# A change to a kernel

A Trainium2 kernel in raw Bass. Each change is traced through the code before it is run; then its result is given, and at the end why.

## The inputs

From the reference program:

~~~python
D_MODEL = 1024
BATCH = 1
SEQ = 512
DEPTH = 1
GRID_W = 64
N_Q_HEADS = 16
N_KV_HEADS = 4
HEAD_DIM = 64
ROPE_THETA = 10000.0
Q_BLOCK = 128
SSD_EXPAND = 2
D_INNER = SSD_EXPAND * D_MODEL
SSD_HEAD_DIM = 64
N_SSD_HEADS = D_INNER // SSD_HEAD_DIM
N_SSD_GROUPS = 4
D_STATE = 128
D_CONV = 5
CHUNK = 128
D_FF = 4 * D_MODEL
EPS = 1e-6
ATTN_Q_DIM = N_Q_HEADS * HEAD_DIM
ATTN_KV_DIM = N_KV_HEADS * HEAD_DIM
CONV_DIM = D_INNER + 2 * N_SSD_GROUPS * D_STATE
D_IN_PROJ = ATTN_Q_DIM + 2 * ATTN_KV_DIM + CONV_DIM + D_INNER + 2 * N_SSD_HEADS + 2 * D_MODEL
DEPTH_2 = 2
N_A = max(1, DEPTH_2 // 2)
N_B = DEPTH_2 - N_A
D_RNN = 1280
RNN_BLOCKS = 10
RNN_BW = D_RNN // RNN_BLOCKS
CONV_WIDTH = 4
LRU_C = 8.0
N_HEADS = 8
QK_NOPE = 128
QK_ROPE = 64
V_DIM = 128
KV_RANK = 256
Q_RANK = 384
ATTN_SCALE = (QK_NOPE + QK_ROPE) ** -0.5
_drawn_inputs = setup_inputs
def setup_inputs(seed=0):
    out = dict(first_inputs(seed))
    for name, value in second_inputs(seed + 1).items():
        if name != "x":
            out[name + "_2"] = value
    return out
def setup_inputs(seed=0):
    import zlib
    import numpy as np
    out = dict(_drawn_inputs(seed))
    spreads = {}
    factors = {'norm1_w': 8.0,
     'norm2_w': 5.822,
     'q_norm_w': 8.0,
     'k_norm_w': 8.0,
     'conv_b': 8.0,
     'ssd_D': 8.0,
     'ssd_norm_w': 8.0,
     'norm_a_2': 4.027,
     'b_rg_2': 8.0,
     'b_ig_2': 8.0,
     'norm_kv_2': 8.0,
     'kv_norm_2': 8.0,
     'norm_b_2': 8.0,
     'q_norm_2': 8.0,
     'final_norm_2': 2.839}
    for name, (base, spread) in spreads.items():
        noise = np.random.default_rng([zlib.crc32(name.encode()), seed]).standard_normal(out[name].shape)
        drawn = base * np.exp(spread * noise) if base else spread * noise
        out[name] = __import__('jax').numpy.asarray(drawn.astype(out[name].dtype))
    for name, factor in factors.items():
        out[name] = (out[name] * factor).astype(out[name].dtype)
    return out
~~~

## The kernel

This version passes the check below. Parts that the changes do not touch are left out, as marked.

~~~python
from contextlib import ExitStack
import concourse.bass as bass
from concourse import mybir
F32 = mybir.dt.float32
F32R = mybir.dt.float32r
BF16 = mybir.dt.bfloat16
ALU = mybir.AluOpType
ACT = mybir.ActivationFunctionType
AX = mybir.AxisListType.X
P = 128
D_MODEL, SEQ = 1024, 512
N_Q, N_KV, HD = 16, 4, 64
D_INNER, N_GROUPS, D_STATE, N_SSD = 2048, 4, 128, 32
D_FF = 4096
D_RNN, RNN_BLOCKS = 1280, 10
N_HEADS, QK_NOPE, QK_ROPE, V_DIM, KV_RANK, Q_RANK = 8, 128, 64, 128, 256, 384
# ... lines 17 to 20 left out
NCH = SEQ // P
PAIRS = D_INNER // P
# ... lines 23 to 27 left out
RT = D_RNN // P
# ... lines 29 to 53 left out
def between(i):
    g, pg = i // PPG, i % PPG
    names = []
    if i + 1 < PAIRS:
        names.append(("xs", i + 1))
    else:
        names.append(("ga", EARLY_IN_SCAN[i][0]))
    if g + 1 < N_GROUPS and pg >= 2:
        names.append(("B" if pg == 2 else "C", g + 1))
    if g:
        names += [("so", g - 1, m) for m in range(pg * KT // PPG, (pg + 1) * KT // PPG)]
    if i + 1 < PAIRS:
        names.append(("z", i + 1))
    names += [("ga", m) for m in EARLY_IN_SCAN.get(i, ())[(i + 1 == PAIRS):]]
    return names
# ... lines 69 to 159 left out
TILES, ORDER, N_SLABS = plan()
# ... lines 161 to 175 left out
CONV_AT = {n: q for q, n in enumerate(CONV)}
NORMS = ([("n1", KT), ("ssd", PAIRS)] + [(name, 1) for name in QK] + [("n2", KT), ("na", KT), ("nkv", KT), ("ckv", CKT), ("cq", CQT), ("fin", KT)])
NORM_AT, STAT_AT, _n = {}, {}, 0
for _j, (_name, _w) in enumerate(NORMS):
# ... lines 180 to 182 left out
ROOT_AT = {name: j for j, name in enumerate(TOKEN_NORMS)}
POOLED = {"ssd": PAIRS - 1, "n2": KT - 2, "na": KT - 1, "nkv": KT - 1, "fin": KT - 2}
POOL_AT, SUM_AT, SQ_USED, _p, _s = {}, {}, [], 0, 0
for _name, _w in NORMS:
    POOL_AT[_name] = _p
    for _k in range(_w):
        if _k < POOLED.get(_name, 0):
            _p += _k > 0
            SQ_USED.append(("pool", max(_p, POOL_AT[_name] + 1)))
        else:
            _s += 1
            SQ_USED.append(("pe", _s))
# ... lines 195 to 199 left out
def slab_of(name):
    return TILES[name][1] // BPS
# ... lines 202 to 207 left out
class Steps:
    def __init__(self, eng, sem):
        self.eng, self.sem, self.n = eng, sem, 0
# ... lines 211 to 213 left out
    def settle(self):
        self.eng.wait_ge(self.sem, self.n)
def build(nc, d):
    with ExitStack() as ctx:
        stack = [ctx]
        def sb(name, shape, dt=F32):
            return stack[-1].enter_context(nc.sbuf_tensor(name, shape, dt))
        def sem(name):
            return ctx.enter_context(nc.semaphore(name))
        class Arena:
            def __enter__(self):
                stack.append(ExitStack())
# ... lines 226 to 237 left out
        tbc = sb("dt_bias_and_A_log", [P, 4 * N_SSD])
# ... lines 239 to 255 left out
        with Arena():
            ga_early = sb("gates_early", [P, N_EARLY, SEQ])
            with Arena():
                piece = [sb(f"ada_piece{b}", [P, ADA_W]) for b in range(ADA_RING)]
                acc = sb("ada_acc", [P, ADA_W])
            with Arena():
# ... lines 262 to 268 stand in the diff
                CB = [sb(n, [P, SEQ]) for n in ("CB_f", "CB_b")]
                prev = sb("states", [P, 2, 3, P])
                xsF = [sb(f"x_feat{b}", [P, SEQ]) for b in range(2)]
                R2 = 2 * N_SSD
# ... lines 273 to 278 stand in the diff
                rope1 = sb("rope1_table", [P, 2, SEQ])
                kHL = [sb(f"k_hi_over_lo{g}", [P, SEQ], F32R) for g in range(N_KV)]
                kH = [sb(f"k_hi{g}", [HD + 1, SEQ], F32R) for g in range(N_KV)]
                qHH = [sb(f"q_hi_twice{b}", [P, SEQ], F32R) for b in range(Q_RING)]
# ... lines 283 to 318 left out
        bank = [ctx.enter_context(nc.psum_tensor(f"bank{i}", [P, SEQ], F32)) for i in range(8)]
        PST = bank[2]
        XT, STF, STB, YP = bank[3:7]
        M, S, OP, DEN = bank[3:5], bank[5:7], bank[7], bank[4]
# ... lines 323 to 340 left out
        hiA, hiB, hiC, hiY, hiK, hiX = (sem(f"hi_{n}") for n in "ABCYKX")
        rdyA, rdyB, rdyC, rdyY, rdyK, rdyX = (sem(f"ready_{n}") for n in "ABCYKX")
        dt_turned = sem("dt_turned")
        sp_x, sp_e = sem("softplus_arg"), sem("softplus_exp")
# ... lines 345 to 350 stand in the diff
                                                                           "CB_psum", "CB_masked"))
        m_ready, ce_ready, st_done, rec_done = sem("M_ready"), sem("CE_ready"), sem("states_psum"), sem("states_run")
        y_done, y_ev, yz_ready = sem("y_psum"), sem("y_out"), sem("y_gated")
        k_ready, q_ready, fills = sem("k_ready"), sem("q_ready"), sem("fills")
# ... lines 355 to 389 left out
        def _(sp):
# ... lines 391 to 401 left out
            whole = (N_SLABS - RAW_RING + 1) // RAW_RING * RAW_RING
# ... lines 403 to 407 left out
            for s in range(whole, N_SLABS):
# ... lines 409 to 415 left out
        def _(pool):
            def fill_attention():
                parts = [(vv[:, :, :, HD:HD + 1], 1.0)]
                parts += [(r32(kH[g][HD:HD + 1, :]), 1.0) for g in range(N_KV)]
                for n, (part, value) in enumerate(parts):
                    nc.gpsimd.memset(part, value).then_inc(fills, 1)
                    pool.wait_ge(fills, n + 1)
            def add_square(norm, k):
# ... lines 424 to 433 left out
                nc.gpsimd.tensor_tensor(sq_sum[:, :], first[:, :], sq[n % 2][:, :], ALU.add).then_inc(sq_added, 1)
            squares = {}
            for i in range(1, PAIRS - 1):
                squares.setdefault(slab_of((between(i + 1) or [("so", N_GROUPS - 1, 0)])[0]) + 4, []).append(("ssd", i))
            for norm, kind in (("n2", "wo"), ("na", "m2"), ("nkv", "oa"), ("fin", "ob")):
                for m in range(1, POOLED[norm]):
                    tile = (kind, FQ - 1, m) if kind == "m2" else (kind, 1, m) if kind == "oa" else (kind, m)
                    squares.setdefault(min((TILES[tile][1] + TILES[tile][2] - 1) // BPS + RING, N_SLABS), []).append((norm, m))
            def add_probs(h):
# ... lines 443 to 445 left out
                nc.gpsimd.tensor_tensor(den_sum[:, P:SEQ], PT2[:, 0, P:SEQ], PT2[:, 1, P:SEQ], ALU.add).then_inc(den_added, 1)
                for c in range(2, NCH):
                    pool.wait_ge(exp2, NCH * h + c + 1)
                    pool.wait_ge(den_added, (NCH - 1) * h + c - 1)
                    nc.gpsimd.tensor_tensor(den_sum[:, c * P:SEQ], den_sum[:, c * P:SEQ], PT2[:, c, c * P:SEQ], ALU.add)\
                        .then_inc(den_added, 1)
            heads = {}
            for h in range(N_HEADS):
                last = ("gh", h + 2) if 0 < h < N_HEADS - 2 else ("qn", min(h + 1, N_HEADS - 1))
                at = (TILES[last][1] + TILES[last][2] - 1) // BPS + (1 if h + 2 < N_HEADS else RAW_RING)
                heads.setdefault(min(at, N_SLABS), []).append(h)
            def rotate(name):
                j = QK_AT[name]
                pool.wait_ge(s_rope, 16)
                pool.wait_ge(swapped, j + 1)
                if j:
# ... lines 462 to 467 stand in the diff
            def low(n, done):
                b = n % RING
                pool.wait_ge(hi_done, done)
# ... lines 471 to 480 stand in the diff
                    add_probs(h)
                if s == fill_at:
                    pool.wait_ge(lo_done, s)
                    pool.wait_ge(rdyB, PAIRS)
# ... lines 485 to 493 left out
            for norm, k in squares.get(N_SLABS, ()):
                add_square(norm, k)
        @block.scalar
        def _(act):
# ... lines 498 to 500 left out
            def hi_upto(s):
                while state["hi"] <= min(s, N_SLABS - 1):
                    n = state["hi"]
                    act.wait_ge(w_in[n % RAW_RING], 16 * (n // RAW_RING + 1))
                    if n >= RING:
                        act.wait_ge(gemm_done, LAST_TILE.get(n - RING, 0) + 1)
                    A(whi[n % RING][:, :], raw[n % RAW_RING][:, :], ACT.Copy).then_inc(hi_done, 1)
                    state["hi"] += 1
            def tile_in(name):
                hi_upto(slab_of(name) + AHEAD)
                wait_tile(act, name)
            def square(norm, k, src, scale=1.0):
# ... lines 513 to 516 left out
                A(sq[n % 2][:, :], src, ACT.Square, scale=scale).then_inc(sq_ready, 1)
            def root(norm, scale):
                act.wait_ge(stat_mm, SUM_AT[norm])
                A(by_token(norm), PST[:, 0:NCH], ACT.Sqrt, bias=eps, scale=scale).then_inc(std_ready, 1)
            def keep_rows(norm, out):
                act.wait_ge(rows_ready, ROOT_AT[norm] + 1)
                A(out[:, :], PST[:, :], ACT.Copy).then_inc(rows_kept, 1)
            act.wait_ge(s_in, 64)
            act.wait_ge(vec_prep, 1)
            A(cth, col("c", 0, KT), ACT.Tanh, scale=0.5).then_inc(c_th, 1)
# ... lines 527 to 531 left out
            for k in range(KT):
                act.wait_ge(nfull, k + 1)
                A(aH[:, k, :], t[k % 2][:, :], ACT.Identity, bias=modc[:, k:k + 1]).then_inc(hiA, 1)
# ... lines 535 to 541 left out
            def gate_early(name):
                tile_in(name)
                inc_evac(A(ga_early[:, name[1], :], gb(name)[:, :], ACT.Tanh, scale=0.5), name)
            def z_act(i):
# ... lines 546 to 548 left out
                A(zth[i % 2], gb(("z", i))[:, :], ACT.Tanh, scale=0.5).then_inc(z_th, 1)
            tile_in(("dt",))
            inc_evac(A(dtF, gb(("dt",))[0:R2, :], ACT.Copy), ("dt",))
            act.wait_ge(sp_x, 1)
            A(dtw[:, :, :], dtw[:, :, :], ACT.Exp).then_inc(sp_e, 1)
            A(tbc[:, R2:2 * R2], tbc[:, R2:2 * R2], ACT.Exp).then_inc(sp_e, 1)
            act.wait_ge(lam_e, 1)
# ... lines 556 to 561 stand in the diff
            act.wait_ge(cs_sb, 1)
            act.dma_start(d["cs"], csF).then_inc(cs_dram, 16)
            conv_act(("C", 0))
            act.wait_ge(tot_e, 1)
            A(wS[:, :, :], dtw[:, :, :], ACT.Exp).then_inc(wdec, 1)
            def load_cs(i):
                src = d["cs"].rearrange("(d h) n -> d h n", d=2)[:, 2 * i:2 * i + 2, :]
                act.dma_start(csB[:, :, :].rearrange("p (d h) n -> p d h n", d=2),
                              src.partition_broadcast(P)).then_inc(csb_in, 16)
# ... lines 571 to 574 left out
            for i in range(PAIRS):
                g = i // PPG
                if i % PPG == 0:
                    act.wait_ge(bt_done, g + 1)
                    A(BT[:, :, :], STB[:, :], ACT.Copy).then_inc(bt_ev, 1)
                act.wait_ge(csb_in, 16 * (i + 1))
                if i:
                    act.wait_ge(y_done, i)
# ... lines 583 to 596 stand in the diff
                    load_cs(i + 1)
                for name in between(i):
                    if name[0] == "z":
                        z_act(i + 1)
                    elif name[0] == "ga":
                        gate_early(name)
                    elif name[0] == "so":
                        hi_upto(slab_of(name) + AHEAD)
# ... lines 605 to 607 left out
                A(bH[:, i % KT, :], t_yz[i % 2], ACT.Copy, scale=w05[:, i:i + 1]).then_inc(hiB, 1)
                square("ssd", i, t_yz[i % 2], 0.5)
            hi_upto(slab_of(("so", N_GROUPS - 1, KT - 1)) + AHEAD)
            root("ssd", 1.0 / D_INNER)
            act.wait_ge(y_done, PAIRS)
            act.wait_ge(ce_ready, PAIRS)
            act.dma_start(rope1[:, :, :], d["rope1"]).then_inc(s_rope, 16)
            def qk_copy(name):
# ... lines 616 to 620 left out
                inc_evac(A(t[j % 2][:, :], gb(name)[:, :], ACT.Copy, scale=col(name[0] + "n")), name)
            def qk_root(name):
# ... lines 623 to 629 left out
                A(out[:, :], PST[:, :], ACT.Sqrt, bias=eps).then_inc(qk_std, 1)
            def max_row(h):
                act.wait_ge(rows_done, h + 1)
                A(qL[h % Q_RING][HD:HD + 1, :], ROW[0:1, :], ACT.Copy, scale=-1.0).then_inc(row_ready, 1)
            for n, name in enumerate(QK):
                hi_upto(slab_of(name) + AHEAD)
# ... lines 636 to 640 left out
                if name == ("q", QT - 3):
                    hi_upto(slab_of(("ga", EARLY_IN_QK[name])) + AHEAD)
# ... lines 643 to 646 left out
                if n == KVT:
                    for c in range(NCH):
# ... lines 649 to 651 left out
                        inc_evac(A(vv[:, c, :, 0:HD], gb(("v", c))[:, 0:N_KV * HD].rearrange("p (g d) -> p g d", g=N_KV),
                                   ACT.Copy), ("v", c))
            def round_pair(u):
                act.wait_ge(turned, u + 1)
                A(bH[:, u, :], OT[:, :], ACT.Copy).then_inc(hiB, 1)
            qk_root(QK[-1])
            for h in range(N_Q):
                for c in range(NCH):
# ... lines 660 to 663 left out
                    if (h, c) == (0, 2):
                        gate_early(("ga", EARLY_IN_QK[QK[-1]]))
                        hi_upto(slab_of(("gs", 0)) + AHEAD)
                    A(PT[:, c, :], S[n % 2][:, :], ACT.Exp, scale=HD ** -0.5).then_inc(exp_done, 1)
# ... lines 668 to 680 left out
            for m in range(KT):
                if m >= 2:
                    act.wait_ge(mrg, m - 1)
                if m >= N_EARLY:
                    tile_in(("ga", m))
                    inc_evac(A(t[m % 2][:, :], gb(("ga", m))[:, :], ACT.Tanh, scale=0.5), ("ga", m))
                tile_in(("gs", m))
                inc_evac(A(t[2 + m % 2][:, :], gb(("gs", m))[:, :], ACT.Tanh, scale=0.5), ("gs", m))
                hi_upto(slab_of(("wa", m)) + AHEAD)
                act.wait_ge(mrg, m + 1)
                A(cH[:, m, :], t[4 + m % 2][:, :], ACT.Copy, scale=0.5).then_inc(hiC, 1)
                hi_upto(slab_of(("gs" if m + 1 < N_EARLY else "ga", m + 1) if m + 1 < KT else ("wo", 0)) + AHEAD)
# ... lines 693 to 696 left out
            for m in range(KT):
                hi_upto(slab_of(("wo", m)) + AHEAD)
# ... lines 699 to 701 left out
            for k in range(KT):
                act.wait_ge(nfull, KT + k + 1)
                A(aH[:, k, :], t[k % 2][:, :], ACT.Identity, bias=modc[:, 3 * KT + k:3 * KT + k + 1]).then_inc(hiA, 1)
            for f in range(FQ):
# ... lines 706 to 713 left out
                for m in range(KT):
                    hi_upto(slab_of(("m2", f, m)) + AHEAD)
                    if f == FQ - 1:
                        wait_evac(act, ("m2", f, m))
                        A(aH[:, m, :], xF[:, m, :], ACT.Copy, scale=col("na", m)).then_inc(hiA, 1)
# ... lines 719 to 722 left out
            def conv_first(n):
# ... lines 724 to 727 left out
                A(xacc[n % XB][:, :], gb(("xb", n))[:, :], ACT.Identity, scale=col("cw2", 3 * RT + n),
                  bias=col("cb2", n)).then_inc(c20, 1)
            def conv_hi(n):
# ... lines 731 to 733 left out
                A(xH[n % XB][:, :], xacc[n % XB][:, :], ACT.Copy).then_inc(hiX, 1)
            def gates(n):
# ... lines 736 to 744 left out
                inc_evac(A(t[4 + n % 2][:, :], gb(("ig", n))[:, :], ACT.Tanh, scale=0.5,
                           bias=hbr[:, RT + n:RT + n + 1]), ("ig", n))
                wait_evac(act, ("rg", n))
                A(t2[:, n, :], t[2][:, :], ACT.Tanh, scale=nsp[:, n:n + 1], bias=nsp[:, n:n + 1]).then_inc(t2_done, 1)
                if n:
                    act.wait_ge(am1_done, n)
                A(t[3][:, :], t[2][:, :], ACT.Exp, scale=nsp2[:, n:n + 1], bias=nsp2[:, n:n + 1]).then_inc(a_exp, 1)
            def roots(first, count):
                for n in range(first, first + count):
# ... lines 754 to 756 left out
                    A(root_v[n % 2][:, :], t[n % 2][:, :], ACT.Sqrt, scale=-0.25).then_inc(s_done, 1)
                for n in range(first, first + count):
                    A(t2[:, n, :], t2[:, n, :], ACT.Identity, bias=ones[:, 0:1]).then_inc(a_full, 1)
            def gate_tanh(n):
# ... lines 761 to 764 left out
                A(sil[n % 2][:, :], gb(("gt", n))[:, :], ACT.Tanh, scale=0.5).then_inc(g_th, 1)
            def gate_hi(n):
                act.wait_ge(y2_ready, n + 1)
                dst, ev = (bH[:, n, :], hiB) if n < KT else (yH[n - KT][:, :], hiY)
                A(dst, yF[:, :], ACT.Copy, scale=0.5).then_inc(ev, 1)
# ... lines 770 to 786 left out
            for m in range(KT):
                hi_upto(slab_of(("oa", 1, m)) + AHEAD)
                wait_evac(act, ("oa", 1, m))
                A(aH[:, m, :], xF[:, m, :], ACT.Copy, scale=col("nkv", m)).then_inc(hiA, 1)
# ... lines 791 to 796 left out
            for k in range(KT):
# ... lines 798 to 801 left out
                A(bH[:, k, :], xF[:, k, :], ACT.Copy, scale=col("nb", k)).then_inc(hiB, 1)
# ... lines 803 to 814 left out
            for i in range(CKT):
                act.wait_ge(ck_x, i + 1)
                A(ckH[:, i, :], t[i % 2][:, :], ACT.Copy).then_inc(hiK, 1)
# ... lines 818 to 820 left out
            def gate_tanh2(h):
# ... lines 822 to 825 left out
                A(G[h % 3][:, :], gb(("gh", h))[:, :], ACT.Tanh, scale=0.5).then_inc(gh_th, 1)
# ... lines 827 to 831 left out
            def key_hi(h):
                tile_in(("kn", h))
                A(knH[h % 2][:, :], gb(("kn", h))[:, :], ACT.Copy).then_inc(kn_hi, 1)
            def query_hi(h):
                tile_in(("qn", h))
                A(qnH[h % 2][:, :], gb(("qn", h))[:, :], ACT.Copy).then_inc(qn_hi, 1)
            def max_row2(h):
                act.wait_ge(rows2, h + 1)
                A(qrL[h % 2][QK_ROPE:QK_ROPE + 1, :], M[0][0:1, :], ACT.Copy, scale=-1.0).then_inc(row2, 1)
            def round_head(h):
                act.wait_ge(yb, h + 1)
                A(aH[:, h, :], t[2][:, :], ACT.Copy, scale=0.5).then_inc(hiA, 1)
            for i in range(CQT):
                act.wait_ge(ck_x, CKT + i + 1)
                A(cqH[:, i, :], t[i % 2][:, :], ACT.Copy).then_inc(hiK, 1)
# ... lines 847 to 854 left out
            for h in range(N_HEADS):
                for c in range(NCH):
# ... lines 857 to 861 left out
                    A(PT2[:, c, c * P:SEQ], S[n % 2][:, c * P:SEQ], ACT.Exp,
                      scale=(QK_NOPE + QK_ROPE) ** -0.5).then_inc(exp2, 1)
# ... lines 864 to 876 left out
            for m in range(KT):
                hi_upto(slab_of(("ob", m)) + AHEAD)
# ... lines 879 to 882 left out
        def _(pe):
            mm = nc.tensor.matmul
# ... lines 885 to 896 left out
            def split_mm(out, lh, ll, rh, rl, first, last):
                mm(out, lh, rh, start=first, stop=False)
                mm(out, lh, rl, start=False, stop=False)
                return mm(out, ll, rh, start=False, stop=last)
            def feature_tile(name, hi, lo, ready=None, mid=None):
                start(name)
                blocks = TILES[name][2]
                for k, (b, o) in enumerate(weights(name)):
# ... lines 905 to 911 left out
            def tile_pair(names, hi, lo, ready):
# ... lines 913 to 915 left out
                for k, parts in enumerate(zip(*(weights(name) for name in names))):
# ... lines 917 to 930 left out
            def sum_squares(src, first, last):
                for c in range(NCH):
                    ins = mm(PST[:, c:c + 1], src[:, c * P:(c + 1) * P], ones[:, 0:1], start=(first and c == 0),
                             stop=(last and c == NCH - 1))
                return ins
            def stat(norm, k):
                n0, w = STAT_AT[norm]
                pooled = POOLED.get(norm, 0)
# ... lines 939 to 945 left out
            def qk_stat(name):
# ... lines 947 to 952 left out
                mm(PST[:, :], blk64, sq[n % 2][:, :], start=True, stop=True).then_inc(stat_mm, 1)
# ... lines 954 to 959 left out
            def ada_reduce(src, j):
# ... lines 961 to 963 left out
                for b in range(ADA_W // P):
                    ins = mm(ADA[:, b:b + 1], src[:, b * P:(b + 1) * P], ones[:, 0:1], start=True, stop=True)
# ... lines 966 to 973 left out
            for c in range(NCH):
                ins = nc.tensor.transpose(XT[:, c * R2:(c + 1) * R2], dtF[:, c * P:(c + 1) * P], ident[0:R2, 0:R2])
# ... lines 976 to 979 left out
            for c in range(NCH):
                for dd, tri in ((0, trif), (1, trib)):
                    r = slice(dd * N_SSD, (dd + 1) * N_SSD)
                    mm(STB[:, c * R2 + dd * N_SSD:c * R2 + (dd + 1) * N_SSD], tri, aT[:, c, r], start=True, stop=True)
                    mm(YP[r, c * P:(c + 1) * P], aT[:, c, r], tri, start=True, stop=True)
                ins = mm(STF[:, c * R2:(c + 1) * R2], ones, aT[:, c, :], start=True, stop=True)
# ... lines 986 to 994 left out
                half = name[1] % 2 * PPG
                feature_tile(name, lambda k: bH[:, half + k, :], lambda k: bL[:, half + k, :], (rdyB, PPG * name[1]), mid)
            for i in range(PAIRS):
                g, pg = i // PPG, i % PPG
# ... lines 999 to 1004 stand in the diff
                if pg == 0:
                    pe.wait_ge(conv_done, CONV_AT[("C", g)] + 1)
                    if g:
                        pe.wait_ge(bt_ev, g)
# ... lines 1009 to 1012 left out
                    for c in range(NCH):
                        w = slice(c * P, (c + 1) * P)
                        ins = mm(STF[:, w], BF[g % 2][:, w], CF[g % 2][:, w], start=True, stop=True)
                    ins.then_inc(cb_done, 1)
                names = between(i)
# ... lines 1018 to 1020 left out
                pe.wait_ge(xs_sc, i + 1)
# ... lines 1022 to 1024 left out
                    pe.wait_ge(rec_done, i)
                for c in range(NCH - 1):
                    mm(STF[:, c * P:(c + 1) * P], BT[:, c, :], XS[0][:, c, :], start=True, stop=True)
                    ins = mm(STB[:, c * P:(c + 1) * P], BT[:, c + 1, :], XS[1][:, c + 1, :], start=True, stop=True)
# ... lines 1029 to 1035 stand in the diff
                    pe.wait_ge(y_ev, i)
                halves = [slice(hh * HD, (hh + 1) * HD) for hh in range(2)]
                for c in range(NCH):
                    w = slice(c * P, (c + 1) * P)
                    for hh, hp in enumerate(halves):
# ... lines 1041 to 1052 stand in the diff
                mixer_tile(("so", N_GROUPS - 1, m), mid=(lambda: stat("ssd", PAIRS - 1)) if m == 0 else None)
            W2 = KVT * P
            def value_tiles():
                blk = list(weights(("v", 0)))
# ... lines 1057 to 1065 left out
            def scores_for_max(h, i):
# ... lines 1067 to 1072 left out
                mm(M[i % 2][:, :], qHH[h % Q_RING][:, i * P:(i + 1) * P], kHL[h // 4][:, :], start=True,
# ... lines 1074 to 1081 left out
            def scores(h, c):
# ... lines 1083 to 1087 left out
                w = slice(c * P, (c + 1) * P)
                if n >= 2:
                    pe.wait_ge(exp_done, n - 1)
                mm(S[n % 2][:, :], kHL[g][:, w], qHH[b][:, :], start=True, stop=False)
                mm(S[n % 2][:, :], kH[g][:, w], qL[b][:, :], start=False, stop=True).then_inc(qk_done, 1)
            def values(h, c):
# ... lines 1094 to 1097 left out
                for i in range(NCH):
                    ins = mm(OQ[h % 2][:, i * W:(i + 1) * W], PT[:, c, i * P:(i + 1) * P], vv[:, c, h // 4, :],
                             start=(c == 0 and i == 0), stop=(c == NCH - 1 and i == NCH - 1))
                ins.then_inc(pv_done, 1)
            def turn_pair(u):
                pe.wait_ge(o_ev, 2 * (u + 1))
                if u:
                    pe.wait_ge(rdyB, PAIRS + u)
# ... lines 1106 to 1114 left out
            for n, name in enumerate(QK):
# ... lines 1116 to 1120 left out
                if name in (("q", QT - 3), ("q", QT - 2)):
                    if name[1] == QT - 3:
                        pe.wait_ge(y_ev, PAIRS)
# ... lines 1124 to 1148 left out
            for m in range(KT):
# ... lines 1150 to 1152 left out
                feature_tile(("wa", m), in_b, in_b_lo, (rdyB, PAIRS))
# ... lines 1154 to 1230 left out
            def scores_for_max2(h, i):
# ... lines 1232 to 1248 left out
                mm(M[i % 2][:, w], identb, mask_qk, start=False, stop=True).then_inc(mxd2, 1)
# ... lines 1250 to 1254 left out
            def scores2(h):
                b = h % 2
                pe.wait_ge(row2, h + 1)
                for c in range(NCH):
# ... lines 1259 to 1266 left out
                    mm(S[n % 2][:, w], identb, mask_kq, start=False, stop=True).then_inc(qk2, 1)
            def values2(h, c):
# ... lines 1269 to 1272 left out
                mm(OP[:, q], vm[:, c, h % VHEADS, :], PT2[:, c, q], start=(c == 0), stop=(c == NCH - 1)).then_inc(pv2, 1)
            def denominator(h):
# ... lines 1275 to 1278 left out
                mm(DEN[:, P:SEQ], ones, den_sum[:, P:SEQ], start=True, stop=True).then_inc(den_done, 1)
# ... lines 1280 to 1318 left out
        def _(ve):
# ... lines 1320 to 1324 left out
            v(V.tensor_scalar(w05, col("ssdn", 0, PAIRS), 0.5, None, ALU.mult))
# ... lines 1326 to 1329 left out
            v(V.tensor_scalar(csl, cth, 0.5, 0.5, ALU.mult, ALU.add))
            v.settle()
            v(V.tensor_tensor(csl, csl, col("c", 0, KT), ALU.mult))
            v.settle()
            def ada_add(p, into):
# ... lines 1335 to 1343 left out
                else:
                    ve.wait_ge(ada_acc, p)
                    V.scalar_tensor_tensor(into[:, :], src[:, :], csl[:, k:k + 1], into[:, :], ALU.mult,
                                           ALU.add).then_inc(ada_acc, 1)
            def ada_finish(j):
                ve.wait_ge(ada_red, j + 1)
                w = slice(2 * KT * j, 2 * KT * (j + 1))
                V.tensor_tensor(modc[:, w], ADA[:, 0:2 * KT], col("bada", 2 * KT * j, 2 * KT), ALU.add)\
# ... lines 1352 to 1358 left out
            def norm_split(n0, gain, hi, lo, hi_sem, hi0, rdy, shift=None):
                def low(k):
# ... lines 1361 to 1363 left out
                    else:
                        ins = V.scalar_tensor_tensor(lo[:, k, :], t[k % 2][:, :], shift(k), r32(hi[:, k, :]), ALU.add,
# ... lines 1366 to 1385 left out
            v(V.scalar_tensor_tensor(gain1, modc[:, KT:2 * KT], 1.0, col("norm1", 0, KT), ALU.add, ALU.mult))
            v.settle()
            wait_rows("n1")
            norm_split(0, lambda k: gain1[:, k:k + 1], aH, aL, hiA, 0, rdyA, lambda k: modc[:, k:k + 1])
            def log1p(e, z, z2, p):
                v(V.tensor_scalar(p, e, 2.0, None, ALU.add))
                v.settle()
                v(V.reciprocal(p, p))
                v.settle()
                v(V.scalar_tensor_tensor(z, e, 2.0, p, ALU.mult, ALU.mult))
                v.settle()
                v(V.scalar_tensor_tensor(z2, z, 0.25, z, ALU.mult, ALU.mult))
                v.settle()
                v(V.tensor_scalar(p, z2, 1.0 / (2 * LOG_TERMS + 1), None, ALU.mult))
                v.settle()
                for k in range(LOG_TERMS - 1, 0, -1):
                    v(V.scalar_tensor_tensor(p, p, 1.0 / (2 * k + 1), z2, ALU.add, ALU.mult))
                    v.settle()
                v(V.scalar_tensor_tensor(p, p, 1.0, z, ALU.add, ALU.mult))
                v.settle()
            def conv_taps(name):
# ... lines 1407 to 1410 left out
                v(V.tensor_scalar(out[:, :], src[:, :], cwh[:, 2 * 24 + i:2 * 24 + i + 1],
                                  cwh[:, 5 * 24 + i:5 * 24 + i + 1], ALU.mult, ALU.add))
                v.settle()
                for n, j in enumerate((0, 1, 3, 4)):
                    sh = j - 2
                    o = slice(max(0, -sh), SEQ - max(0, sh))
                    s = slice(max(0, sh), SEQ + min(0, sh))
                    ins = V.scalar_tensor_tensor(out[:, o], src[:, s], cwh[:, j * 24 + i:j * 24 + i + 1], out[:, o],
                                                 ALU.mult, ALU.add)
                    if n < 3:
                        v(ins)
                        v.settle()
                    else:
                        inc_evac(ins, name)
            def conv_silu(name):
# ... lines 1426 to 1429 left out
                V.scalar_tensor_tensor(dst[:, :], t[2 + q % 2][:, :], 1.0, out[:, :], ALU.add, ALU.mult)\
                    .then_inc(conv_done, 1)
            def z_gate(i):
                name = ("z", i)
                ve.wait_ge(z_th, i + 1)
                inc_evac(V.scalar_tensor_tensor(zth[i % 2], zth[i % 2], 1.0, gb(name)[:, :], ALU.add, ALU.mult), name)
            ve.wait_ge(dt_turned, 1)
            psum = XT[:, 0:NCH * R2].rearrange("p (c r) -> p c r", c=NCH)
            bias = tbc[:, None, 0:R2].broadcast_to([P, NCH, R2])
            v(V.tensor_tensor(dtT[:, :, :], psum, bias, ALU.add))
            v.settle()
            V.scalar_tensor_tensor(dtw[:, :, :], dtT[:, :, :], -1.0, dtT[:, :, :], ALU.mult, ALU.min).then_inc(sp_x, 1)
            ve.wait_ge(sp_e, 1)
# ... lines 1443 to 1448 stand in the diff
            for name in (("B", 0), ("C", 0)):
                conv_taps(name)
                conv_silu(name)
# ... lines 1452 to 1457 stand in the diff
            conv_taps(("xs", 0))
            ve.wait_ge(wdec, 1)
            v(V.tensor_tensor(wS[:, :, :], wS[:, :, :], dtT[:, :, :], ALU.mult))
            v.settle()
            conv_silu(("xs", 0))
            z_gate(0)
            def so_evac(name):
# ... lines 1465 to 1468 left out
                else:
                    inc_evac(V.tensor_tensor(xF[:, m, :], xF[:, m, :], gb(name)[:, :], ALU.add), name)
# ... lines 1471 to 1474 left out
                                       ALU.subtract).then_inc(rdyB, 1)
            for i in range(PAIRS):
                g, pg = i // PPG, i % PPG
                ve.wait_ge(xt_done, i + 1)
# ... lines 1479 to 1485 stand in the diff
                ins.then_inc(xs_sc, 1)
                if i:
                    gated_low(i - 1)
                if pg == 0:
                    ve.wait_ge(cb_done, g + 1)
                    for buf, tri in zip(CB, (trif, trib)):
                        V.tensor_tensor(buf[:, :].rearrange("p (c l) -> p c l", c=NCH),
# ... lines 1493 to 1495 left out
                V.tensor_tensor(Ex[:, :, :], Ex[:, :, :], CF[g % 2][:, None, :].broadcast_to([P, 4, SEQ]), ALU.mult)\
                    .then_inc(ce_ready, 1)
                names = between(i)
                if i + 1 < PAIRS:
                    conv_taps(names.pop(0))
                ve.wait_ge(st_done, i + 1)
                v(V.tensor_copy(prev[:, 0, 0, :], STF[:, 0:P]))
                v(V.tensor_copy(prev[:, 1, 2, :], STB[:, 2 * P:3 * P]))
                for n in (1, 2):
                    v.settle()
                    for dd, slot, src in ((0, n, n - 1), (1, 2 - n, 3 - n)):
                        ps = (STF, STB)[dd]
                        c = n if dd == 0 else 3 - n
                        for hh in range(2):
                            hp = slice(hh * HD, (hh + 1) * HD)
                            h = dd * N_SSD + 2 * i + hh
                            st = ps[:, (c if dd == 0 else c - 1) * P + hh * HD:(c if dd == 0 else c - 1) * P + (hh + 1) * HD]
                            ins = V.scalar_tensor_tensor(prev[:, dd, slot, hp], prev[:, dd, src, hp],
                                                         decB[:, c, h:h + 1], st, ALU.mult, ALU.add)
                            if n == 2 and dd == 1 and hh == 1:
# ... lines 1516 to 1519 left out
                    if name[0] in ("B", "C"):
                        conv_taps(name)
                ve.wait_ge(cb_ev, 2 * (g + 1))
                for dd in range(2):
# ... lines 1524 to 1529 stand in the diff
                for name in between(i):
                    if name[0] in ("xs", "B", "C"):
                        conv_silu(name)
                if i + 1 < PAIRS:
                    z_gate(i + 1)
                ve.wait_ge(y_done, i + 1)
                wait_evac(ve, ("z", i))
                yz = t_yz[i % 2]
                V.scalar_tensor_tensor(yz, yz, col("ssdD", i), YP[:, :], ALU.mult, ALU.add).then_inc(y_ev, 1)
                ve.wait_ge(y_ev, i + 1)
                V.tensor_tensor(yz, yz, zth[i % 2], ALU.mult).then_inc(yz_ready, 1)
            gated_low(PAIRS - 1)
# ... lines 1542 to 1547 left out
            def rotated(name):
                ve.wait_ge(rot_step, 2 * (QK_AT[name] + 1))
                v(V.tensor_tensor(t[3][:, :], t[3][:, :], t[2][:, :], ALU.add))
                v.settle()
# ... lines 1552 to 1555 left out
            def half_inverse(name, half):
                ve.wait_ge(qk_std, QK_AT[name] + 1)
                src, w = std_last if name == QK[-1] else std, slice(half * SEQ // 2, (half + 1) * SEQ // 2)
                v(V.reciprocal(rstd[:, w], src[:, w]))
            def turn_k(j):
# ... lines 1561 to 1563 left out
                for hh in range(2):
                    g, hp = 2 * j + hh, slice(hh * HD, (hh + 1) * HD)
                    ins = V.tensor_tensor(t[2][0:HD, :], t[3][hp, :], rstd[hp, :], ALU.mult)
                    if hh:
                        ins.then_inc(rope_done, 1)
                        ve.wait_ge(rope_done, QK_AT[("k", j)] + 1)
                    else:
                        v(ins)
                        v.settle()
                    v(V.tensor_copy(kHL[g][0:HD, :], t[2][0:HD, :]))
                    v(V.tensor_copy(kH[g][0:HD, :], t[2][0:HD, :]))
                    v.settle()
# ... lines 1576 to 1581 left out
            def split_q(h):
                b, u = h % Q_RING, h // 2
                own, other = (slice(0, HD), slice(HD, P)) if h % 2 == 0 else (slice(HD, P), slice(0, HD))
# ... lines 1585 to 1588 left out
                v.settle()
                V.tensor_tensor(qL[b][0:HD, :], qF[own, u, :], r32(qHH[b][own, :]), ALU.subtract).then_inc(q_ready, 1)
            def share(h):
# ... lines 1592 to 1599 left out
                v.settle()
                V.tensor_tensor(out, o[:, :, 0:HD], inv[:, :, None].broadcast_to([P, NCH, HD]), ALU.mult).then_inc(o_ev, 1)
            def split_pair(u):
                ve.wait_ge(hiB, PAIRS + u + 1)
# ... lines 1604 to 1646 left out
            ve.wait_ge(rdyB, PAIRS + QT)
            for m in range(KT):
# ... lines 1649 to 1663 left out
                V.tensor_tensor(out[:, :], out[:, :], xF[:, m, :], ALU.add).then_inc(mrg, 1)
# ... lines 1665 to 1751 left out
            def decay(n):
                ve.wait_ge(t2_done, n + 1)
                ve.wait_ge(a_exp, n + 1)
                V.scalar_tensor_tensor(t2[:, n, :], t[3][:, :], 1.0, t2[:, n, :], ALU.add, ALU.mult).then_inc(am1_done, 1)
# ... lines 1756 to 2050 left out
~~~

## The check

Each version is built for the chip and then run in the instruction-level simulator with its race detector on. The run must end, and the outputs must be finite and agree with the reference within bounds. A version can fail by a data race, a semaphore race, a deadlock, NaN or inf, wrong values, a read of memory that it has not written, or a refusal by the build. The simulator fills memory that was never written with NaN and refuses most reads of bytes that still belong to an earlier tile.

## Change 1, to the kernel above

~~~diff
--- before.py
+++ after.py
@@ -262,7 +262,7 @@
                 csB = sb("cs_rows", [P, 4, SEQ])
                 Ex = sb("C_decayed", [P, 4, SEQ])
                 Dm = sb("M", [P, 4, SEQ])
-                XS = [sb(n, [P, NCH, P]) for n in ("X_state_f", "X_state_b", "X_f", "X_b")]
+                XS = [sb(n, [P, NCH, P]) for n in ("X_state_f", "X_state_b", "X_tok")]
                 BF = [sb(f"B_feat{b}", [P, SEQ]) for b in range(2)]
                 CF = [sb(f"C_feat{b}", [P, SEQ]) for b in range(2)]
                 BT = sb("B_tok", [P, NCH, P])
@@ -273,6 +273,7 @@
                 dtT, csT, aT, wS, decB, dtw = (sb(n, [P, NCH, R2]) for n in ("dt", "cs", "a", "dt_decay", "chunk_decay",
                                                                               "dt_work"))
                 dtx = sb("dt_work2", [P, NCH, R2])
+                lnT, lnCs = dtx, sb("log_dt_minus_cs", [P, NCH, R2])
                 dtF = Dm[0:R2, 1, :]
                 csF = Dm[0:R2, 0, :]
             with Arena():
@@ -345,6 +346,8 @@
         a_ready, cs_done, cs_ev, tot_e, cs_sb, cs_dram = (sem(n) for n in ("dt_a", "cs_psum", "cs_tok", "decay_arg",
                                                                            "cs_rows_sb", "cs_rows_dram"))
         wdec, decb = sem("decay_state"), sem("decay_chunk")
+        dt_floor, ln_ready, lncs_ready, back_exp, x_kept = (sem(n) for n in (
+            "dt_floor", "log_dt", "log_dt_minus_cs", "backward_exponents", "x_by_token"))
         csb_in, e_ready, ed_ready = sem("cs_in"), sem("C_decay"), sem("M_exp")
         conv_th, conv_done, z_th = sem("conv_tanh"), sem("conv_done"), sem("z_tanh")
         xt_done, xs_sc, bt_done, bt_ev, cb_done, cb_ev = (sem(n) for n in ("x_turned", "x_scaled", "B_turned", "B_tok",
@@ -462,6 +465,21 @@
                     pool.wait_ge(rope_done, j)
                 nc.gpsimd.tensor_tensor(t[3][:, :], t[j % 2][:, :], rope1[:, 0, :], ALU.mult).then_inc(rot_step, 1)
                 nc.gpsimd.tensor_tensor(t[2][:, :], t[2][:, :], rope1[:, 1, :], ALU.mult).then_inc(rot_step, 1)
+            def backward_exponents(i):
+                pool.wait_ge(csb_in, 16 * (i + 1))
+                if i:
+                    pool.wait_ge(y_done, i)
+                else:
+                    pool.wait_ge(lncs_ready, 1)
+                for r in (2, 3):
+                    h = N_SSD + 2 * i + r % 2
+                    for c in range(NCH):
+                        w = slice(c * P, (c + 1) * P)
+                        nc.gpsimd.tensor_scalar(Dm[:, r, w], csB[:, r, w], lnCs[:, c, h:h + 1], lnT[:, c, h:h + 1],
+                                                ALU.add, ALU.min).then_inc(back_exp, 1)
+            backward = {}
+            for i in range(PAIRS):
+                backward.setdefault(slab_of((between(i))[0]) + 4, []).append(i)
             turns = {}
             for name in QK:
                 turns.setdefault(slab_of(name) + RING + (QK_AT[name] <= KVT), []).append(name)
@@ -471,10 +489,12 @@
                 nc.gpsimd.tensor_tensor(wlo[b][:, :], raw[n % RAW_RING][:, :], r32(whi[b][:, :]), ALU.subtract)\
                     .then_inc(lo_done, 1)
             fill_at = slab_of(("so", N_GROUPS - 1, KT - 1))
-            stops = sorted({0, fill_at, *turns, *squares, *heads, N_SLABS} - {n for n in (*turns, *squares) if n > N_SLABS})
+            stops = sorted({0, fill_at, *turns, *squares, *heads, *backward, N_SLABS} - {n for n in (*turns, *squares) if n > N_SLABS})
             for s, end in zip(stops, stops[1:]):
                 for name in turns.get(s, ()):
                     rotate(name)
+                for i in backward.get(s, ()):
+                    backward_exponents(i)
                 for norm, k in squares.get(s, ()):
                     add_square(norm, k)
                 for h in heads.get(s, ()):
@@ -556,6 +576,8 @@
             A(lt[:, RT:2 * RT], lt[:, 0:RT], ACT.Exp).then_inc(lam_l, 1)
             conv_act(("B", 0))
             hi_upto(slab_of(("C", 0)) + AHEAD)
+            act.wait_ge(dt_floor, 1)
+            A(lnT[:, :, :], lnT[:, :, :], ACT.Ln).then_inc(ln_ready, 1)
             act.wait_ge(cs_done, 1)
             A(csF, YP[0:R2, :], ACT.Copy).then_inc(cs_sb, 1)
             A(decB[:, :, :], STF[:, 0:NCH * R2], ACT.Exp).then_inc(decb, 1)
@@ -583,14 +605,19 @@
                 A(Ex[:, :, :], csB[:, :, :], ACT.Exp).then_inc(e_ready, 1)
                 if between(i):
                     hi_upto(slab_of(between(i)[0]) + AHEAD)
-                for r in range(4):
-                    h = (r // 2) * N_SSD + 2 * i + r % 2
-                    for c in range(NCH):
-                        w = slice(c * P, (c + 1) * P)
-                        a(A(Dm[:, r, w], csB[:, r, w], ACT.Abs, bias=csT[:, c, h:h + 1]))
-                    if r % 2:
-                        a.settle()
-                        A(Dm[:, r - 1:r + 1, :], Dm[:, r - 1:r + 1, :], ACT.Exp, scale=-1.0).then_inc(ed_ready, 1)
+                chunks = [(r, 2 * i + r, c, slice(c * P, (c + 1) * P)) for r in range(2) for c in range(NCH)]
+                for r, h, c, w in chunks:
+                    a(A(Dm[:, r, w], csB[:, r, w], ACT.Abs, bias=csT[:, c, h:h + 1]))
+                a.settle()
+                if i == 0:
+                    act.wait_ge(ln_ready, 1)
+                for r, h, c, w in chunks:
+                    ins = A(Dm[:, r, w], Dm[:, r, w], ACT.Exp, bias=lnT[:, c, h:h + 1], scale=-1.0)
+                ins.then_inc(ed_ready, 1)
+                act.wait_ge(xt_done, i + 1)
+                A(XS[2][:, :, :], XT[:, :], ACT.Copy).then_inc(x_kept, 1)
+                act.wait_ge(back_exp, 2 * NCH * (i + 1))
+                A(Dm[:, 2:4, :], Dm[:, 2:4, :], ACT.Exp).then_inc(ed_ready, 1)
                 if i + 1 < PAIRS:
                     act.wait_ge(e_ready, i + 1)
                     act.wait_ge(ed_ready, 2 * (i + 1))
@@ -999,6 +1026,7 @@
                 pe.wait_ge(conv_done, CONV_AT[("xs", i)] + 1)
                 if i:
                     pe.wait_ge(xs_sc, i)
+                    pe.wait_ge(x_kept, i)
                 for c in range(NCH):
                     ins = nc.tensor.transpose(XT[:, c * P:(c + 1) * P], xsF[i % 2][:, c * P:(c + 1) * P], ident)
                 ins.then_inc(xt_done, 1)
@@ -1029,7 +1057,8 @@
                 ins.then_inc(st_done, 1)
                 for name in names:
                     mixer_tile(name)
-                pe.wait_ge(m_ready, 2 * (i + 1))
+                pe.wait_ge(m_ready, 3 * (i + 1))
+                pe.wait_ge(x_kept, i + 1)
                 pe.wait_ge(ce_ready, i + 1)
                 pe.wait_ge(rec_done, i + 1)
                 if i:
@@ -1041,12 +1070,10 @@
                         mm(YP[hp, w], XS[2][:, c, hp], Dm[:, hh, w], start=True, stop=False)
                     if c:
                         for hh, hp in enumerate(halves):
-                            mm(YP[hp, w], prev[:, 0, c - 1, hp], Ex[:, hh, w], start=False, stop=False)
+                            ins = mm(YP[hp, w], prev[:, 0, c - 1, hp], Ex[:, hh, w], start=False, stop=(c == NCH - 1))
                     if c < NCH - 1:
                         for hh, hp in enumerate(halves):
-                            mm(YP[hp, w], prev[:, 1, c, hp], Ex[:, 2 + hh, w], start=False, stop=False)
-                    for hh, hp in enumerate(halves):
-                        ins = mm(YP[hp, w], XS[3][:, c, hp], Dm[:, 2 + hh, w], start=False, stop=True)
+                            ins = mm(YP[hp, w], prev[:, 1, c, hp], Ex[:, 2 + hh, w], start=False, stop=True)
                 ins.then_inc(y_done, 1)
             pe.wait_ge(nfull, KT)
             for m in range(KT):
@@ -1443,6 +1470,7 @@
             log1p(dtw[:, :, :], decB[:, :, :], dtx[:, :, :], wS[:, :, :])
             v(V.scalar_tensor_tensor(dtT[:, :, :], dtT[:, :, :], 0.0, wS[:, :, :], ALU.max, ALU.add))
             v.settle()
+            V.tensor_scalar(lnT[:, :, :], dtT[:, :, :], 1e-37, None, ALU.max).then_inc(dt_floor, 1)
             ve.wait_ge(sp_e, 2)
             V.scalar_tensor_tensor(aT[:, :, :], dtT[:, :, :], -1.0, tbc[:, None, R2:2 * R2].broadcast_to([P, NCH, R2]),
                                    ALU.mult, ALU.mult).then_inc(a_ready, 1)
@@ -1452,6 +1480,8 @@
             ve.wait_ge(cs_done, 1)
             v(V.tensor_scalar(csT[:, :, :], STB[:, 0:NCH * R2], -1.0, None, ALU.mult))
             v.settle()
+            ve.wait_ge(ln_ready, 1)
+            V.tensor_tensor(lnCs[:, :, :], csT[:, :, :], lnT[:, :, :], ALU.add).then_inc(lncs_ready, 1)
             ve.wait_ge(decb, 1)
             V.tensor_tensor(dtw[:, :, :], STF[:, 0:NCH * R2].rearrange("p (c r) -> p c r", c=NCH), csT[:, :, :],
                             ALU.add).then_inc(tot_e, 1)
@@ -1479,7 +1509,7 @@
                 if i:
                     ve.wait_ge(y_done, i)
                 xt = XT[:, :].rearrange("p (c h d) -> p c h d", c=NCH, h=2)
-                for n, (buf, tab, dd) in enumerate(((XS[0], wS, 0), (XS[1], wS, 1), (XS[2], dtT, 0), (XS[3], dtT, 1))):
+                for n, (buf, tab, dd) in enumerate(((XS[0], wS, 0), (XS[1], wS, 1))):
                     h0 = dd * N_SSD + 2 * i
                     ins = V.tensor_tensor(buf[:, :, :].rearrange("p c (h d) -> p c h d", h=2), xt,
                                           tab[:, :, h0:h0 + 2, None].broadcast_to([P, NCH, 2, HD]), ALU.mult)
@@ -1524,6 +1554,8 @@
                     ve.wait_ge(ed_ready, 2 * i + dd + 1)
                     V.tensor_tensor(Dm[:, 2 * dd:2 * dd + 2, :], Dm[:, 2 * dd:2 * dd + 2, :],
                                     CB[dd][:, None, :].broadcast_to([P, 2, SEQ]), ALU.mult).then_inc(m_ready, 1)
+                ve.wait_ge(m_ready, 3 * i + 2)
+                V.tensor_tensor(Dm[:, 0:2, :], Dm[:, 0:2, :], Dm[:, 2:4, :], ALU.add).then_inc(m_ready, 1)
                 for name in names:
                     if name[0] == "so":
                         so_evac(name)
~~~

### Trace

1. The hunks, in order.
- `XS` shrinks to three buffers; `XS[2]` is `X_tok`.
- `lnT` aliases `dtx`; `lnCs` is new, [128, 4, 64] fp32, 1 KiB per partition. One 2 KiB `XS` buffer goes.
- Five new semaphores.
- Pool: `backward_exponents(i)` reads `csB` rows 2, 3, `lnCs`, `lnT`, writes `Dm` rows 2, 3; scheduled through `stops`.
- ACT: `Ln` in place on `lnT`.
- ACT loop: Abs and Exp with bias `lnT` on `Dm` rows 0, 1; copy of PSUM `XT` (`bank[3]`) into `XS[2]`; Exp on rows 2:4.
- PE: waits `x_kept`, `m_ready` 3(i+1); the `XS[3]` matmuls go, `stop` moves.
- DVE: `dt_floor`, `lnCs`, two scalings of `XT` instead of four, add of `Dm` halves.

2. `lnT` and `lnCs`. `log1p` uses `dtx` as `z2` and ends in `v.settle()`, so the `max` into `lnT` follows its reads. ACT waits `dt_floor` 1, runs `Ln`, raises `ln_ready`. DVE waits `ln_ready` 1 after the settled `csT` write, writes `lnCs`. Pool at i = 0 waits `lncs_ready` 1, which covers both tables. ACT waits `ln_ready` at i = 0 before using `lnT` as bias. Is there a cycle? `dt_floor` needs only `sp_e` 1, issued earlier on ACT; `Ln` precedes `act.wait_ge(cs_done, 1)`. None. The floor 1e-37 gives ln about -85, finite.

3. Values. `csT` is minus the cumulative sum. Forward: exp(-|cs_l - cs_s| + ln dt_s) is decay times dt_s, the partition being the source token s. Backward: min(cs_l - cs_s + ln dt_s, ln dt_s); where the decay argument is non-positive it passes unchanged, elsewhere it is capped at dt_s and the mask in `CB[1]` removes it. The sum of both masked matrices multiplies the unscaled x. Head index: r = 2 gives `N_SSD + 2i`, r = 3 gives `N_SSD + 2i + 1`, as in the old formula. The algebra is equal.

4. Counts. `ed_ready`: two per pair, kept. `back_exp`: 2 × 4 = 8 per pair; ACT waits 8, 16, ... 128. `m_ready`: three per pair; i = 0 DVE waits 2, PE waits 3; i = 15 waits 47 and 48. `x_kept`: one per pair. Pool's operands are all SBUF, legal for GpSimd.

5. `Dm` and `csB`. Rows 2, 3 of pair i-1 are last read by DVE's add (`m_ready` 3i), which PE waits for before `y_done` i; Pool waits `y_done` i. Closed. `load_cs(i + 1)` overwrites `csB` after ACT waits `ed_ready` 2(i+1), which follows `back_exp` 8(i+1), so Pool's reads are complete. `csF`, `dtF` sit in rows 0, 1, which Pool does not write. `XS[2]` is rewritten by ACT after `act.wait_ge(y_done, i)`, read by PE after `x_kept` i+1. Closed.

6. PSUM flags on `YP`. Per chunk c the two halves lie on partitions 0-63 and 64-127, different quadrants. c = 0: start, then backward with stop. c = 1, 2: start, forward, backward with stop. c = 3: start, forward with stop; `ins` is that last matmul. Each chunk's group closes before the next `start=True` clears the bank's bits. Sound.

7. `XT`, `bank[3]`, now has two readers. PE: transposes, `ins.then_inc(xt_done, 1)`. DVE: `ve.wait_ge(xt_done, i + 1)`, `ve.wait_ge(y_done, i)` if i, then two `tensor_tensor` reading `xt`, last raises `xs_sc`. ACT: `act.wait_ge(xt_done, i + 1)` then `A(XS[2][:, :, :], XT[:, :], ACT.Copy)`. Both read all 128 partitions of the bank. Does anything order the two reads?
- ACT's waits before the copy at i = 0: `bt_done` 1, `csb_in` 16, `hi_upto` (`w_in`, `gemm_done`), its own settle, `ln_ready`, `xt_done` 1. No `xs_sc`. DVE does not wait `x_kept`.
- Indirect chain through `gemm_done`: `hi_upto(slab_of(between(i)[0]) + AHEAD)` waits for tiles of slab n - RING. PE waits `xs_sc` i+1 after `names = between(i)` and lines 1018 to 1020. Those lines, and RING and AHEAD, are left out. A ring that feeds the tile ("xs", i+1) must be released by tiles earlier than that tile when AHEAD < RING, which are mostly tiles of pair i-1; these lie after `xs_sc` i, not i+1. The printed lines give no chain to `xs_sc` i+1.
- `bt_done` g+1 applies only at pg = 0; at i = 1, ACT has `csb_in` 32, `y_done` 1, `xt_done` 2. `y_done` 1 and `xt_done` 2 are both waited for by DVE too, before its reads. They start both engines; they order neither after the other.
- i = 15: the same, `y_done` 15, `xt_done` 16.
The Trainium skill, page "PSUM — Partial Sum Buffer", states that two engines on one bank and quadrant at once raise a collision, a ScalarE read against a VectorE read included, and that the guard must be by bank. In time ACT probably comes later, having Ex, 8 Abs and 8 Exp first; only timing separates them. Before the change DVE alone read `XT` in the loop, so the pair is new. Finding: an unordered ACT and DVE access to `bank[3]`, on each of 16 pairs.

8. Pool's place in `stops`. `backward_exponents(i)` runs at stop `slab_of(between(i)[0]) + 4`, after `low` for earlier slabs. Can it block? It needs `csb_in` 16(i+1) and `y_done` i, which need only tiles of earlier pairs, whose `low` lies at lower slabs. ACT waits `back_exp` after `hi_upto(slab + AHEAD)`; Pool needs `hi_done` up to slab+3 and, for reuse of `wlo`, tiles of slab+3-RING. With AHEAD at least 3 it is met; if smaller, ACT would wait for Pool while Pool waits for `hi_done`. The constants are left out. After `backward_exponents(i)` comes `add_square("ssd", i-1)` at the same stop, whose square ACT issues at the end of pair i-1, before this wait. No cycle in the printed lines; a deadlock stays possible.

9. PE's new wait `x_kept` i before the next transposes: ACT's copy of pair i-1 needs only `xt_done` i and earlier waits, and PE already waited `x_kept` i before `y_done` i. Met.

10. Weighing. Counts, values, flags and the SBUF hand-overs close. The missing order between ACT's copy of `XT` and DVE's reads of `xt` holds on every schedule as a gap in the semaphores, from the first pairs on; whether the detector flags read against read on a bank is the remaining doubt, and the check names PSUM bank conflicts as races. The deadlock of step 8 is only possible and ranks below. The forecast is a data race on `bank[3]`.

Verdict before the run: it fails with a data race (chance of passing: 25 in 100).

### Result

The version failed with a data race.

~~~text
PsumBankConflict: PSUM bank conflict (core 0): Activation READ(bank3) and the earlier DVE READ(bank3) both use PSUM bank 3, partitions 0-31, and nothing orders them: the earlier instruction is DVE instruction #77 and engine Activation is only synchronized with DVE instructions through #74.
Prior Instruction I-14320 : DVE TensorTensor out=[dt.float32@X_state_b_set:[[512, 128], [1, 512]]] in=[dt.float32@bank3_set:[[512, 128], [1, 512]], dt.float32@dt_decay_set+32:[[256, 128], [64, 4], [1, 2], [0, 64]]] op=AluOpType.mult  update:S[x_scaled]++1
Current Instruction I-1494 : ACT Activation wait:S[x_turned]>=1 out=[dt.float32@X_tok_set:[[512, 128], [1, 512]]] in=[dt.float32@bank3_set:[[512, 128], [1, 512]], 0, 1, 0] func=ActivationFunctionType.Copy  update:S[x_by_token]++1
~~~

## Trying a fix

Step 7 found this fault: `bank3` is `XT`, DVE instruction #77 is the second scaling, into `X_state_b`, and I-1494 is ACT's copy into `X_tok`, waiting only `x_turned` >= 1. ACT knows DVE through #74 only; it must also wait `xs_sc` i + 1 on every pair.

~~~diff
--- before.py
+++ after.py
@@ -616,4 +616,5 @@
                 ins.then_inc(ed_ready, 1)
                 act.wait_ge(xt_done, i + 1)
+                act.wait_ge(xs_sc, i + 1)
                 A(XS[2][:, :, :], XT[:, :], ACT.Copy).then_inc(x_kept, 1)
                 act.wait_ge(back_exp, 2 * NCH * (i + 1))
~~~

DVE's second scaling raises `xs_sc`, so the copy follows both bank reads, and PE's next transposes already wait `x_kept`. DVE reaches that scaling without needing ACT's later work of the same pair, so no cycle shows. The next `xs_sc` increment follows `x_kept`, then `xt_done`, hence follows ACT's wait. The remaining risk is what the race may have hidden: Pool's place among the slabs, where left-out constants decide whether ACT and Pool can block each other. Chance of passing: 76 in 100.

The patched version passed the check.

The run confirms that ACT's wait for `xs_sc` i + 1 removes the conflict and that ACT and Pool do not block each other in the simulator; it was not run on a chip. The patch cures the fault and keeps the whole change. It gives up the overlap of ACT's copy with DVE's two reads, which the bank does not allow, and the freedom for the copy to come before them. The `xt_done` wait before it is now redundant.

## Why change 1 failed

The rule comes from the Trainium skill, page "PSUM — Partial Sum Buffer": two engines on one bank and quadrant at once collide, a ScalarE read against a VectorE read included. Before the change DVE alone read `XT` in the printed loop, so no second reader needed an order.

On a chip the fault would strike when the two reads overlap in time: that page reports status 1004 and mostly wrong data for colliding readers. Not run on a chip.

The trace in hindsight. Step 7 decided it, by the real cause. One remark is false: step 10 says the check names PSUM bank conflicts as races, but the printed check lists only data and semaphore races, and it is the result that counts this conflict as a data race. Step 7's weighing of a chain through `gemm_done` rested on left-out lines and on the premise AHEAD < RING; the message confirms no such chain at i = 0. It also settles step 10's doubt: read against read is flagged. Step 8's possible deadlock rested on unprinted RING and AHEAD; the patched version keeps the same `backward` stop and the `back_exp` wait and its run ends, so it was no second fault in the simulator. Step 6's `stop` handling and step 3's algebra also stand unchanged in the patched version.

To carry over. When a change lets a second engine use the same PSUM bank and 32-partition quadrant, even only to read it, check that semaphores order the two engines' accesses against each other, directly or through another engine. Both waiting on the TensorE producer does not separate them. Guarding by whole bank, as step 7 puts it, is the simple form of this rule.
